# A change to a kernel

A Trainium2 kernel in Tile. Each change is traced through the code before it is run; then its result is given, and at the end why.

## The inputs

From the reference program:

~~~python
D_MODEL = 1024
BATCH = 1
SEQ = 512
DEPTH = 1
HEAD_DIM = 64
FOX_HEADS = 8
NSA_HEADS = 8
NSA_KV_GROUPS = 2
NSA_REP = NSA_HEADS // NSA_KV_GROUPS
CMP_BLOCK = 32
CMP_STRIDE = 16
CMP_HIDDEN = 256
SLC_BLOCK = 64
SLC_TOPK = 16
WINDOW = 512
Q_BLOCK = 128
REL_BUCKETS = 32
REL_MAX_DIST = 128
D_FF = 4 * D_MODEL
RMS_EPS = 1e-6
NEG_INF = -1e30
FORCED_SCORE = 1e4
SCALE = HEAD_DIM ** -0.5
FOX_W = FOX_HEADS * HEAD_DIM
NSA_W = NSA_HEADS * HEAD_DIM
KV_W = NSA_KV_GROUPS * HEAD_DIM
IN_SPLITS = (FOX_W, FOX_W, FOX_W, FOX_HEADS,
             NSA_W, KV_W, KV_W, KV_W, KV_W, KV_W, KV_W, 3 * NSA_HEADS,
             D_MODEL, D_MODEL)
IN_WIDTH = sum(IN_SPLITS)
N_META = 16
BLOCK = 128
PAD = BLOCK - N_META
WINDOW_2 = 128
A_HEADS = 8
A_KV_HEADS = 2
A_HEAD_DIM = 64
B_HEADS = 8
B_HEAD_DIM = 64
B_Q_RANK = 256
B_KV_RANK = 128
IDX_HEADS = 4
IDX_DIM = 64
TOPK_MAX = 256
N_BUCKETS = 32
MAX_DISTANCE = 128
TOTAL_HEADS = A_HEADS + B_HEADS
EPS = 1e-6
NEG = -1e30
def setup_inputs(seed=0):
    out = dict(first_inputs(seed))
    for name, value in second_inputs(seed + 1).items():
        if name != "x":
            out[name + "_2"] = value
    return out
def setup_inputs(seed=0):
    import zlib
    import numpy as np
    out = dict(_drawn_inputs(seed))
    spreads = {}
    factors = {'cmp_pe_k': 4.62,
     'b_gates_2': 8.0,
     'q_norm_g_2': 8.0,
     'kv_norm_g_2': 4.542,
     'idx_k_ln_g_2': 4.916,
     'idx_k_ln_b_2': 8.0,
     'sinks_2': 29.869,
     'rel_bias_2': 2.739,
     'ffn_norm_g_2': 3.489}
    for name, (base, spread) in spreads.items():
        noise = np.random.default_rng([zlib.crc32(name.encode()), seed]).standard_normal(out[name].shape)
        drawn = base * np.exp(spread * noise) if base else spread * noise
        out[name] = jnp.asarray(drawn.astype(out[name].dtype))
    for name, factor in factors.items():
        out[name] = (out[name] * factor).astype(out[name].dtype)
    return out
~~~

## The kernel

This version passes the check below. Parts that the changes do not touch are left out, as marked.

~~~python
from contextlib import ExitStack
import numpy as np
import concourse.bass as bass
import concourse.tile as tile
from concourse import mybir
F32 = mybir.dt.float32
F32R = mybir.dt.float32r
BF16 = mybir.dt.bfloat16
AF = mybir.ActivationFunctionType
OP = mybir.AluOpType
AX = mybir.AxisListType
PSUM = bass.MemoryType.PSUM
DRAM = bass.MemoryType.DRAM
P = 128
T = 512
D = 1024
KD = 8
DH = 64
NMETA = 16
TK = T + NMETA
CPAD = 64
HT = TK // 2
NTAIL = 2
NEG = -1e30
EPS = 1e-6
NF2 = 22
PTS = 384
PTW = 3 * PTS + T
F2_GROUPS = [8, 8, 6]
W_UB, W_ASC, W_UA = 656, 1008, 384
IN1 = {}
_o = 0
for _n, _w in (("fq", 512), ("fk", 512), ("fv", 512), ("fl", 8), ("nq", 512), ("kc", 128), ("vc", 128),
               ("ksl", 128), ("vsl", 128), ("kwn", 128), ("vwn", 128), ("ng", 24), ("ga", 1024), ("gb", 1024)):
    IN1[_n] = (_o, _w)
    _o += _w
IN2 = {}
_o = 0
for _n, _w in (("aq", 512), ("ak", 128), ("av", 128), ("bq", 256), ("bkv", 128), ("iq", 256), ("ik", 64),
               ("iw", 4), ("ga", 1024), ("gb", 1024)):
    IN2[_n] = (_o, _w)
    _o += _w
def interleave(a, b):
    r, k = [], len(a) // len(b)
    for i, x in enumerate(a):
        r.append(x)
        if i % k == k - 1 and i // k < len(b):
            r.append(b[i // k])
    return r
def panel_order():
    o = ["fl", "fq0", "fk0", "fv0", "kc", "fq1", "fk1", "w1k0", "fv1", "w1k1", "vc", "w1k2", "fq2", "w1k3",
         "fk2", "w1v0", "fv2", "w1v1", "fq3", "w1v2", "fk3", "w1v3", "fv3",
         "ksl", "kwn", "vsl", "vwn", "nq0", "nq1"]
    o += ["nq2", "nq3"] + ["brf%d" % m for m in range(4)] + ["ga%d" % m for m in range(8)]
    o += ["gb%d" % m for m in range(8)] + ["brn%d" % m for m in range(4)] + ["wo%d" % m for m in range(8)]
    for g in range(4):
        o += ["fa%d" % (8 * g + i) for i in range(8)] + ["fb%d_%d" % (m, g) for m in range(8)]
# ... lines 58 to 64 stand in the diff
        gu = [c + str(i) for i in range(j, j + n) for c in ("2fg", "2fu")]
        d = ["2fd%d_%d" % (m, g) for m in range(8)]
        keep = ["2fd%d_2" % m for m in range(8)]
        o += interleave(gu, keep[4:]) if g == 2 else gu
        o += interleave(d, keep[:4]) if g == 1 else d if g == 0 else []
        j += n
    return o
ORDER = panel_order()
NPAN = len(ORDER)
def _ktiles(w):
    k, m = w.shape
    return w.reshape(k // P, P, m).transpose(1, 0, 2).reshape(P, -1)
def panel_arrays(a):
    w1, w2 = a["w_in"][0], a["w_in_2"][0]
    def c1(n, s, w):
        return w1[:, IN1[n][0] + s:IN1[n][0] + s + w]
    def c2(n, s, w):
        return w2[:, IN2[n][0] + s:IN2[n][0] + s + w]
    out = {}
    out["fl"] = _ktiles(np.concatenate([c1("fl", 0, 8), c1("ng", 0, 24)], 1))
    for p in range(4):
        for n in ("fq", "fk", "fv", "nq"):
            out[n + str(p)] = _ktiles(c1(n, 128 * p, 128))
    for n in ("kc", "vc", "ksl", "vsl", "kwn", "vwn"):
        out[n] = _ktiles(c1(n, 0, 128))
    for m in range(8):
        out["ga%d" % m] = _ktiles(c1("ga", 128 * m, 128))
        out["gb%d" % m] = _ktiles(c1("gb", 128 * m, 128))
        out["wo%d" % m] = _ktiles(a["w_out"][0][:, 128 * m:128 * m + 128])
        out["2ga%d" % m] = _ktiles(c2("ga", 128 * m, 128))
        out["2gb%d" % m] = _ktiles(c2("gb", 128 * m, 128))
        out["2wo%d" % m] = _ktiles(a["w_out_2"][0][:, 128 * m:128 * m + 128])
        for g in range(4):
            out["fb%d_%d" % (m, g)] = _ktiles(a["w_ff2"][0][1024 * g:1024 * g + 1024, 128 * m:128 * m + 128])
        j = 0
        for g, n in enumerate(F2_GROUPS):
            out["2fd%d_%d" % (m, g)] = _ktiles(a["w_ffn_down_2"][0][128 * j:128 * (j + n), 128 * m:128 * m + 128])
            j += n
    for n, src in (("brf", "w_br_fox"), ("brn", "w_br_nsa"), ("2bra", "w_branch_a_2"), ("2brb", "w_branch_b_2")):
        for m in range(4):
            w = a[src][0]
            out[n + str(m)] = np.concatenate([_ktiles(w[:, 256 * m:256 * m + 128]),
                                              _ktiles(w[:, 256 * m + 128:256 * m + 256])], 1)
    for c in "kv":
        w = a["cmp_w1_" + c][0]
        for q in range(4):
            out["w1%s%d" % (c, q)] = _ktiles(w[512 * q:512 * q + 512])
    wk = a["cmp_w2_k"][0]
    out["w2"] = np.concatenate([_ktiles(np.concatenate([wk, wk], 1)), _ktiles(a["cmp_w2_v"][0])], 1)
    for j in range(32):
        out["fa%d" % j] = _ktiles(a["w_ff1"][0][:, 128 * j:128 * j + 128])
    out["2iq0"], out["2iq1"] = _ktiles(c2("iq", 0, 128)), _ktiles(c2("iq", 128, 128))
    out["2ik"] = _ktiles(w2[:, IN2["ik"][0]:IN2["ik"][0] + 68])
    out["2ak"], out["2av"], out["2bkv"] = _ktiles(c2("ak", 0, 128)), _ktiles(c2("av", 0, 128)), _ktiles(c2("bkv", 0, 128))
    for p in range(4):
        out["2aq%d" % p] = _ktiles(c2("aq", 128 * p, 128))
    for p in range(2):
        out["2bq%d" % p] = _ktiles(c2("bq", 128 * p, 128))
    uq = a["w_uq_2"][0]
    out["2uq"] = np.concatenate([_ktiles(uq[:, 128 * m:128 * m + 128]) for m in range(4)], 1)
    out["2ukv"] = np.concatenate([a["w_uk_2"][0].reshape(P, 512), a["w_uv_2"][0].reshape(P, 512)], 1)
    for j in range(NF2):
        out["2fg%d" % j] = _ktiles(a["w_ffn_gate_2"][0][:, 128 * j:128 * j + 128])
        out["2fu%d" % j] = _ktiles(a["w_ffn_up_2"][0][:, 128 * j:128 * j + 128])
    return out
def _widths():
    w = {n: 1024 for n in ORDER}
    w["fl"] = 256
    w["2ik"] = 8 * 68
    for g, n in enumerate(F2_GROUPS):
        for m in range(8):
            w["2fd%d_%d" % (m, g)] = 128 * n
    return w
WIDTH = _widths()
PV = {}
_o = 0
for _n, _w in (("g_attn", 8), ("g_mlp", 8), ("g_final", 8), ("g2", 8), ("gf2", 8), ("gl2", 8), ("bga", 8), ("bgb", 8),
               ("qn", 2), ("kvn", 1), ("lng", 1), ("lnb", 1), ("bf", 8), ("sink", 8), ("pek", 16), ("pev", 16),
               ("valid", 4)):
    PV[_n] = (_o, _w)
# ... lines 145 to 206 left out
class Prog:
# ... lines 208 to 219 left out
        self.ctx, self.tc, self.I, self.out, self.dbg = ctx, tc, I, out, dbg
# ... lines 221 to 255 left out
    def ps(self, tag, steps=1):
# ... lines 257 to 261 left out
        t = self.pp.tile([P, T], F32, name=self.nm("ps" + tag), tag=tag, bufs=self.psb[tag])
# ... lines 263 to 283 left out
        ps = [x.tensor.name for x in aps if x.space == PSUM]
# ... lines 285 to 399 left out
    def stream(self, gens):
        self.q = list(gens)
# ... lines 402 to 477 left out
            t = self.wpool.tile([P, 1024], F32, name=self.nm("wr"), tag="wr", bufs=self.nwr)
# ... lines 479 to 483 left out
    SPECIAL = ("2ukv",)
# ... lines 485 to 572 left out
        ps = self.ps(tag), self.ps("s")
# ... lines 574 to 582 left out
    def scaled_meta(self, dst, ps, rows=P, M=NMETA):
# ... lines 584 to 591 left out
    def rstd_steps(self, ps, w, n, rows=P, out=None, tmp=None):
# ... lines 593 to 610 left out
        ps = self.ps("t")
        self.nc.tensor.matmul(ps[:, 0:w], self.ones, src, start=True, stop=True)
        return ps[:, 0:w]
    def norm(self, label, n, tiles, out, evac=None, w=T):
# ... lines 615 to 618 left out
            r["ps"] = self.ps("t")[:, 0:w]
            self.nc.tensor.matmul(r["ps"], self.ones, st["sum"], start=True, stop=False)
        def s1():
            self.nc.tensor.matmul(r["ps"], self.ones, st["last"], start=False, stop=True)
        self.chain((label, "sum"), s0, after=tuple(tiles[:-1]) + (("sq", n),))
        steps = [lambda: evac(r["ps"])] if evac else self.rstd_steps(lambda: r["ps"], w, D, out=out)
# ... lines 625 to 681 left out
    def scaled(self, ps, scale=None, R=None, rows=P):
# ... lines 683 to 690 left out
    def q_tile(self, label, scale, ps, put, fox=None, R=None, after=("R",), pool=None):
# ... lines 692 to 715 left out
        self.chain(label, s1, s2, s3, after=after)
    def c_rows(self, label, t, h, r):
        self.chain(label, lambda: self.dma(t[64:68], self.cscr[h, r:r + 4]), after=("fl",))
    def v_tile(self, label, ps, put, meta=None):
# ... lines 720 to 861 left out
        ps = self.ps("d")
# ... lines 863 to 1098 left out
                    st["ps"] = ps = self.ps("s")
# ... lines 1100 to 1114 left out
            pss = st["ps"] = [self.ps("s"), self.ps("s")]
# ... lines 1116 to 1128 left out
                nc.vector.tensor_add(v[0], st["ps"][e][:, 0:256].rearrange("p (i a c) -> p i a c", i=4, a=2), v[1])
# ... lines 1130 to 1157 left out
        after = ("mlpk", "cb", "nq%d" % (2 * g), "nq%d" % (2 * g + 1))
        self.promise(*after)
        self.chain(label, s0, s1, s2, s3, s4, s5, s6, after=after)
    def block1_attention(self):
        nc, tc = self.nc, self.tc
        mm = nc.tensor.matmul
        with ExitStack() as c1:
# ... lines 1165 to 1199 left out
            self.stream([("fl", self.dense_pair(("fl", "fq0"), (self.fl_evac, f0["fq"][0]), (32, P))),
# ... lines 1201 to 1210 left out
            def part(c, q):
                return ("w1%s%d" % (c, q), self.lazy(lambda: self.cmp_part(c, q, blk[c], acc)))
# ... lines 1213 to 1216 left out
            self.stream([("kc", kv("k", kt_k)), fd(f1, "fq"), fd(f1, "fk"), part("k", 0), fd(f1, "fv"), part("k", 1), ("vc", kv("v", kt_v)),
                         part("k", 2), fd(f2, "fq"), part("k", 3), ("mk", self.lazy(lambda: self.cmp_mlp("k", acc))),
                         fd(f2, "fk"), part("v", 0), fd(f2, "fv"), part("v", 1), fd(f3, "fq"), part("v", 2), fd(f3, "fk"), part("v", 3),
                         ("mv", self.lazy(lambda: self.cmp_mlp("v", acc))), fd(f3, "fv"),
# ... lines 1221 to 1241 left out
            ga, gb = {}, {}
# ... lines 1243 to 1251 left out
            q += [("brf%d" % m, self.lazy(lambda m=m: brf(m)), self.heads("of")) for m in range(4)]
# ... lines 1253 to 1292 left out
            q = [("gb%d" % m, self.gate("gb%d" % m, gb, m, pool=self.v)) for m in range(8)]
            q += [("brn%d" % m, self.lazy(lambda m=m: self.branch("brn%d" % m, m, on, "on", ga, gb, lambda k: ("ga%d" % k, "gb%d" % k))))
                  for m in range(4)]
            self.stream(q)
# ... lines 1297 to 1301 left out
    def branch(self, name, m, o, olabel, ga, gb, labels):
# ... lines 1303 to 1306 left out
        def ev(j, ps):
            k = 2 * m + j
            st = {}
            def s1():
                st["t"] = self.tmp()
                nc.vector.tensor_mul(st["t"], gb[k], ps)
# ... lines 1313 to 1321 left out
        yield from self.dense(name, x, 4, ev, sub=2)
# ... lines 1323 to 1331 left out
    def lazy(f):
        yield from f()
# ... lines 1334 to 1336 left out
    def ffn1(self, x, after, last):
# ... lines 1338 to 1374 left out
        for g in range(4):
            self.stream([("a", self.dense("fa%d" % (8 * g + i), self.Xk, KD, ev_a(8 * g + i))) for i in range(8)])
# ... lines 1377 to 1381 left out
            self.stream([("b", self.dense("fb%d_%d" % (m, g), hx(g), 8, ev_b(m, g))) for m in range(8)])
            self.finish()
    def w_out(self, pre, x, after, ready=lambda m: ()):
# ... lines 1385 to 1389 left out
        self.stream([("wo", self.dense(pre + "%d" % m, self.merged_x, 8, ev(m))) for m in range(8)])
# ... lines 1391 to 1504 left out
            st["ps"] = ps = self.ps("t")
# ... lines 1506 to 1593 left out
    def b_kv(self):
        def ev(ps):
# ... lines 1596 to 1613 left out
            self.chain("bkv", *self.meta_cols(st, ps), s4, s5,
# ... lines 1615 to 1617 left out
        yield from self.dense_meta("2bkv", ev)
# ... lines 1619 to 1645 left out
    def b_uq(self):
        def ev(m, ps):
            self.q_tile(("uq", m), 0.125, ps, lambda r: self.qq.__setitem__(m, [x[0] for x in r]), R=self.Rq,
                        after=("Rq",), pool=self.u)
        yield from self.dense("2uq", lambda k: self.bq[k], 2, ev, sub=4)
    def b_ukv(self):
        raw = self.w_get("2ukv")
# ... lines 1653 to 1657 left out
    def b_k(self, p):
        ps = [self.ps("d", 2) for _ in range(2)]
        w = slice(P * p, P * p + P)
        for e in range(2):
            c = slice(HT * e, HT * e + HT)
            self.mm3(ps[e][:, 0:HT], self.uk[0][:, w], self.uk[1][:, w], self.ckT[0][:, c], self.ckT[1][:, c], True, True)
        st = {}
        def parts():
            for hh in range(2):
                for e in range(2):
                    s = slice(64 * hh, 64 * hh + 64)
                    c = slice(HT * e, HT * e + HT)
                    yield st["k"][hh], s, c, ps[e][s, 0:HT]
        def s1():
            st["k"] = [(self.kk(F32R), self.kk(F32R)) for _ in range(2)]
            for (ks, kl), s, c, x in parts():
                self.hi(ks[s, c], x)
        def s2():
            for (ks, kl), s, c, x in parts():
                self.lo(kl[s, c], x, ks[s, c])
            for hh, (ks, kl) in enumerate(st["k"]):
                b, o = 64 * hh, 64 - 64 * hh
                self.dma(ks[o:o + 64], ks[b:b + 64])
                self.dma(kl[o:o + 64], kl[b:b + 64])
            self.bk[p] = st["k"]
        self.chain(("K", p), s1, s2)
    def b_v(self):
        for j in range(5):
            c = slice(0, NMETA) if j == 4 else slice(NMETA + P * j, NMETA + P * j + P)
            n = c.stop - c.start
            ps = self.ps("d", 2)
            self.mm3(ps[0:n], self.ckT[0][:, c], self.ckT[1][:, c], self.uv[0], self.uv[1], True, True)
            src = ps[0:n].rearrange("p (h d) -> p h d", h=8)
            st = {}
            def s1(j=j, src=src, st=st):
                if j == 4:
                    st["v"] = [self.vm[0:NMETA]]
                else:
                    self.bv[j] = st["v"] = [self.v(F32R, (P, 4, P), name="vb") for _ in range(2)]
                for i, v in enumerate(st["v"]):
                    n = 8 // len(st["v"])
                    self.hi(v[:, :, 0:64], src[:, n * i:n * i + n])
            def s2(src=src, st=st):
                for i, v in enumerate(st["v"]):
                    n = 8 // len(st["v"])
                    self.lo(v[:, :, 64:128], src[:, n * i:n * i + n], v[:, :, 0:64])
            self.chain("V", s1, s2)
            yield
# ... lines 1706 to 1870 left out
    def unB_Q(self, u):
        h = u["h"]
        if h % 2 and h < 7:
            self.b_k(h // 2 + 1)
# ... lines 1875 to 1877 left out
    def unB_S(self, i):
        def go(u):
# ... lines 1880 to 1885 left out
            if i == 3 and h == 7:
                self.chain("tail", lambda: None)
# ... lines 1888 to 1934 left out
                    nc.tensor.transpose(pt[0:NMETA, P * k:P * k + P], Pt[:, self.BOFF[k]:self.BOFF[k] + NMETA],
                                        self.ident)
                src = pt[0:NMETA]
                h, l = self.amt[0][0:NMETA], self.amt[1][0:NMETA]
            self.chain((id(u), "T"), lambda: self.hi(h, src), lambda: self.lo(l, src, h))
        return go
    def unB_PV(self, u):
        mm = self.mms
        self.ensure((id(u), "T"))
        h = u["h"]
        g, r = divmod(h, 4)
        hi, lo = u["pt"]
        po = self.ps("o", 2)
        mm(po, self.vm[:, h], self.amt[0], start=True, stop=False)
        mm(po[0:64], self.vm[:, h, 0:64], self.amt[1], start=False, stop=False)
        for j in range(4):
            s = slice(PTS * j + P * j, PTS * j + T)
            vt = self.bv[j][g]
            mm(po[:, P * j:T], vt[:, r], hi[:, s], start=False, stop=False)
            mm(po[0:64, P * j:T], vt[:, r, 0:64], lo[:, s], start=False, stop=j == 3)
        u["done"](po)
    def wa_load(self, h):
        t = self.mpool.tile([P, 256], F32, name=self.nm("wa"), tag="wa", bufs=3)
        self.nc.sync.dma_start(t, self.diagonals(self.v2scr, h, W_UB, 256))
        self.wa[h] = t
    def block2_attention(self):
        nc, tc = self.nc, self.tc
        with ExitStack() as c:
            self.vpool = c.enter_context(tc.tile_pool(name="v2", bufs=1))
            self.apool = c.enter_context(tc.tile_pool(name="a2", bufs=1))
            self.kpool = c.enter_context(tc.tile_pool(name="k2", bufs=1))
            self.mpool = c.enter_context(tc.tile_pool(name="m2", bufs=1))
            self.nv, self.pk = self.nv2, self.pk3
            self.iq, self.ik, self.ak, self.aq, self.av = {}, {}, {}, {}, []
            self.bq, self.qq, self.sc, self.wa, self.bk, self.bv = {}, {}, {}, {}, {}, {}
            self.nbg = self.mpool.tile([P, 16], F32, name="nbg")
            nc.vector.tensor_scalar_mul(self.nbg, self.pv("bga", 0, 16), -1.0)
            self.iw = self.mpool.tile([P, 4, 4], F32, name="iw")
            self.vm = self.mpool.tile([P, 8, P], F32R, name="vm")
            self.avm = self.vm[:, 0:2]
            self.amt = (self.mpool.tile([P, T], F32R, name="amth"), self.mpool.tile([P, T], F32R, name="amtl"))
            for x in (self.vm,) + self.amt:
                nc.gpsimd.memset(x[:].bitcast(F32), 0.0)
            self.mk = self.mpool.tile([P, 1344], BF16, name="mk")
            self.sct = [self.kk() for _ in range(3)]
            self.identb = self.mpool.tile([P, P], BF16, name="identb")
            nc.vector.tensor_copy(self.identb, self.ident)
            self.nsink = self.mpool.tile([P, 8], F32, name="nsink")
            nc.vector.tensor_scalar_mul(self.nsink, self.pv("sink", 0, 8), -1.0)
            oa, oaf, ob, ga, gb = {}, {}, {}, {}, {}
            def bra(m):
                self.ensure("oa")
                def ev(j, ps):
                    k = 2 * m + j
                    t = self.u(name="bra")
                    self.chain(("bra", k), lambda: nc.scalar.copy(t, ps), lambda: self.pieces(
                                   lambda c: nc.gpsimd.tensor_mul(ga[k][:, c], ga[k][:, c], t[:, c]), T),
                               lambda: nc.sync.dma_start(self.gscr[k], ga[k]), after=("2ga%d" % k,))
                yield from self.dense("2bra%d" % m, [oa[k] for k in range(4)], 4, ev, sub=2)
            def gate(c, m, dst):
                k = m + (8 if c == "b" else 0)
                n = "2g%s%d" % (c, m)
                return (n, self.gate(n, dst, m, bias=self.nbg[:, k:k + 1], pool=self.v if k > 13 else self.u))
            def aq(p):
                return ("2aq%d" % p, self.q_proj("2aq%d" % p, 0.125, lambda r: self.aq.__setitem__(p, r)))
            def iq(p):
                return ("2iq%d" % p, self.q_proj("2iq%d" % p, 1.0, lambda r: self.iq.__setitem__(p, r)))
            self.wa_load(0)
            self.wa_load(1)
            self.stream([iq(0), iq(1), ("ik", self.idx_k()), ("ak", self.a_k()), ("av", self.a_v()), aq(0),
                         ("idx", weave(self.idx_all(), self.wv, *[aq(p)[1] for p in (1, 2, 3)],
                                      *[gate("a", m, ga)[1] for m in range(2)]))]
                        + [gate("a", m, ga) for m in range(2, 8)])
            units = []
            for h in range(8):
                units.append(dict(h=h, need=["2aq%d" % (h // 2), "ak", "av"], done=self.o_done(h, oaf, "oaf", False)))
            self.pipeline(units, [(self.unA_S(c), lambda u: [], "s") for c in range(2)],
                          [(self.unA_T(c), lambda u: [(id(u), "S")], "t") for c in range(2)],
                          [(self.unA_PV, lambda u: [(id(u), "T")], "o")])
            self.finish()
# ... lines 2015 to 2026 stand in the diff
                             for i in range(4)],
                          [(self.unB_T(i), lambda u, i=i: [(id(u), "S", min(i, 3))], "t") for i in range(5)],
                          [(self.unB_PV, lambda u: [(id(u), "T"), "V"], "o")])
            self.finish()
            for k in range(8):
                ga[k] = self.u(name="mga")
                nc.sync.dma_start(ga[k], self.gscr[k])
            self.stream([("brb%d" % m, self.lazy(lambda m=m: self.branch("2brb%d" % m, m, ob, "ob", ga, gb,
                                                                        lambda k: (("bra", k), "2gb%d" % k))))
                         for m in range(4)])
            self.finish()
            self.ensure("resid", *[("mg", k) for k in range(8)])
            for p in range(4):
                self.dump("oa", oa[p][0][:], p)
                self.dump("ob", ob[p][0][:], p)
            self.flush()
    def ffn2(self, x, after, last):
        nc = self.nc
        acc, hid, gt = {}, {}, {}
        def ev_g(n):
            def ev(j, ps):
                def s1():
                    gt[n] = self.v(name="gt")
                    nc.vector.tensor_mul(gt[n], ps, self.R)
                def s2():
                    nc.scalar.activation(gt[n], gt[n], AF.Silu)
                self.chain(("g", n), s1, s2, after=("R",))
            return ev
        def ev_u(n):
            def ev(j, ps):
                st = {}
                def s1():
                    nc.vector.tensor_mul(gt[n], gt[n], ps)
                def s2():
                    st["h"] = self.v(F32R, name="hh")
                    self.hi(st["h"][:], gt[n][:])
                def s3():
                    l = self.v(F32R, name="hl")
                    self.lo(l[:], gt[n][:], st["h"][:])
                    hid[n] = (st["h"], l)
                self.chain(("h", n), s1, s2, s3, after=(("g", n),))
            return ev
        def ev_d(m, g):
            def ev(j, ps):
                def s0():
                    acc[m] = self.v(name="acc")
                    nc.scalar.copy(acc[m], ps)
                def s1():
                    nc.vector.tensor_add(acc[m], acc[m], ps)
                def s2():
                    nc.vector.tensor_mul(acc[m], acc[m], self.R)
                    nc.vector.tensor_add(x[m], x[m], acc[m])
                self.chain(("acc", m, g), *[[s0], [s1, s2]][g], after=(("acc", m, g - 1),))
            return ev
        kept = {}
        def keep(m):
            kept[m] = self.w_get("2fd%d_2" % m)
            yield
        keep = [("k", keep(m)) for m in range(8)]
        def half(m, hb, hx):
            cs = slice(hb * T // 2, hb * T // 2 + T // 2)
            ps = self.ps("d")[:, 0:T // 2]
            for k, (a, b) in enumerate(kept[m]):
                h = hx(k)
                self.mm3(ps, a, b, h[0][:, cs], h[1][:, cs], k == 0, k == len(kept[m]) - 1)
                yield
            def s2():
                nc.vector.tensor_mul(acc[m][:, cs], ps, self.R[:, cs])
                nc.vector.tensor_add(x[m][:, cs], x[m][:, cs], acc[m][:, cs])
            self.chain(("x", m, hb), s2, *after(m, hb), after=(("acc", m, 1),))
        jj = 0
        for g, n in enumerate(F2_GROUPS):
            q = []
            for k in range(jj, jj + n):
                q += [("g", self.dense("2fg%d" % k, self.Xk, KD, ev_g(k))),
                      ("u", self.dense("2fu%d" % k, self.Xk, KD, ev_u(k)))]
            if g == 2:
                q = interleave(q, keep[4:])
            self.stream(q)
            self.finish()
# ... lines 2107 to 2116 left out
            self.stream(interleave(q, keep[:4]) if g == 1 else q)
# ... lines 2118 to 2176 left out
        self.pp = ctx.enter_context(tc.tile_pool(name="ps", bufs=1, space=PSUM))
# ... lines 2178 to 2232 left out
~~~

## The check

Each version is built for the chip and then run in the instruction-level simulator with its race detector on. The run must end, and the outputs must be finite and agree with the reference within bounds. A version can fail by a data race, a semaphore race, a deadlock, NaN or inf, wrong values, a read of memory that it has not written, or a refusal by the build. The simulator fills memory that was never written with NaN and refuses most reads of bytes that still belong to an earlier tile. Tile gives a tile its slot at its first write; tiles of one tag take their slots in the order in which the code first writes them, while other ready work may be reordered; a deadlock over slots is found when the kernel is built. The race detector takes semaphore waits and drains, with what follows from them, as order. Queue order serves between TensorE's matmuls and transposes, except in the row-tile case below; on another engine it does not order a compute instruction's write after an earlier compute instruction's read, whatever the distance. It also counts as data races, when nothing orders them, two engines on one PSUM bank and 32-partition quadrant, reads included; two matmuls from different row tiles of one tiling mode into one bank and quadrant; and two Pool instructions in which different Q7 cores both read or both write the same 16 partitions, the cores being counted from each operand's start partition. A wait on an engine's compute instruction covers its earlier compute instructions. Most reads of SBUF or PSUM bytes last written under another tensor's name are refused, padding included.

## Change 1, to the kernel above

~~~diff
--- before.py
+++ after.py
@@ -58,7 +58,7 @@
     o += ["2iq0", "2iq1", "2ik", "2ak", "2av"] + ["2aq%d" % m for m in range(4)]
     o += ["2ga%d" % m for m in range(8)]
     gb = ["2gb%d" % m for m in range(8)]
-    o += ["2bkv", "2bq0", "2bq1"] + ["2bra%d" % m for m in range(4)] + ["2uq", "2ukv"] + gb
+    o += ["2bkv", "2bq0", "2bq1"] + ["2bra%d" % m for m in range(4)] + ["2ukv", "2uq"] + gb
     o += ["2brb%d" % m for m in range(4)] + ["2wo%d" % m for m in range(8)]
     j = 0
     for g, n in enumerate(F2_GROUPS):
@@ -2015,12 +2015,13 @@
             self.osplit(oaf, oa, "oa", lambda p: (("oaf", 2 * p), ("oaf", 2 * p + 1)))
             self.stream([("bkv", self.b_kv()), ("bq0", self.b_q(0)), ("bq1", self.b_q(1))]
                         + [("bra%d" % m, self.lazy(lambda m=m: bra(m))) for m in range(4)]
-                        + [("uq", self.lazy(self.b_uq)), ("ukv", self.lazy(self.b_ukv))])
+                        + [("ukv", self.lazy(self.b_ukv)), (("K", 0), self.lazy(lambda: self.b_k(0) or ())),
+                           ("uq", self.lazy(self.b_uq))])
             self.finish()
             self.ensure("bkv")
             self.promise("tail")
             gbs = [gate("b", m, gb) for m in range(8)]
-            self.stream([gbs[0], (("K", 0), self.lazy(lambda: self.b_k(0) or ())), ("V", self.b_v())] + gbs[1:8 - NTAIL] + [g + (["tail"],) for g in gbs[8 - NTAIL:]])
+            self.stream([gbs[0], ("V", self.b_v())] + gbs[1:8 - NTAIL] + [g + (["tail"],) for g in gbs[8 - NTAIL:]])
             units = [dict(h=h, done=self.o_done(h, ob, "ob")) for h in range(8)]
             self.pipeline(units, [(self.unB_Q, lambda u: ["bkv"], "d")]
                           + [(self.unB_S(i), lambda u: [("uq", u["h"] // 2), ("K", u["h"] // 2), ("tk", 3)], "s")
~~~

### Trace

1. The diff, in order:
- In `panel_order`, `2ukv` moves ahead of `2uq`; both are 1024 wide by `_widths`.
- The first stream in the diff now ends in ukv, `("K", 0)`, uq. This moves a `b_k(0)` call: two PSUM tiles of tag "d", four `kk` tiles, and reads of `self.uk` and `self.ckT`.
- The second stream loses `("K", 0)`; "V" follows `gbs[0]`.

2. Are panels consumed in the order they arrive? Around the edit, `ORDER` reads bkv, bq0, bq1, bra0..3, ukv, uq, 2gb0. The stream takes bkv, bq0, bq1, bra0..3, then `self.w_get("2ukv")`, then nothing for K0, then `dense("2uq", ...)`, then gate b0. `b_k` has no `w_get`. `NPAN` is unchanged, and `panel_arrays` and `WIDTH` are keyed by name. The orders agree for first, middle and last. `SPECIAL` also names 2ukv, not a position. Its handling is on omitted lines.

3. Are `uk` and its halves assigned before `b_k(0)` reads them? `self.lazy(lambda: self.b_k(0) or ())` evaluates `f()` only when the generator is advanced, and it is queued after ukv. `b_k(0)` then reads columns `slice(0, 128)` of both pieces. The assignment is in the omitted tail of `b_ukv`. Before the edit the same item also followed ukv, but a `finish()` and one gate stood between. If the assignment is made directly in the generator, the order suffices. If it were a pending chain, the read could come early; the printed lines do not show such a chain.

4. Is `ckT` ready? It was formerly guarded by `self.ensure("bkv")`, and `b_k(0)` now precedes that line. The chain is `self.chain("bkv", *self.meta_cols(st, ps), s4, s5, ...)`, opened by the first stream item. Between it and K0 stand bq0 and bq1 with 8 K-tiles each, then four bra panels with sub=2 and 4 K-tiles, 32 products in all, then ukv. `bra` also calls `self.ensure("oa")`.
For comparison, `b_uq` reads `self.bq[k]`, from bq chains opened later than bkv, with no ensure on the printed lines. The bkv chain has more steps but starts two panels earlier. The advance rule is on omitted lines, so this is likely, not proved. It remains the riskiest access.

5. PSUM: does `b_k(0)` overfill tag "d"? It takes two tiles with `self.ps("d", 2)`, each [128, 512] fp32, 2048 bytes, one bank. It writes columns 0:264, which is 1056 bytes. Its chain reads them in s1 (`hi`) and s2 (`lo`). The preceding bra3 tiles are read by `nc.scalar.copy(t, ps)`, the first chain step, whose `after` names 2ga labels from an earlier finished stream. Next, uq takes "d" tiles. Formerly b_v took them with the same K chain pending. Each matmul group starts with start True and owns its bank, so no second group's clearing of written bits, which the Trainium skill's PSUM page describes per bank and quadrant, can reach it.

6. Slots of `kk`: K0 requests (hi, lo) twice, four tiles. `sct` holds three, and the next K request is `b_k(1)` from `unB_Q` at h = 1. uq names `pool=self.u`, bra `self.u`, gate b0 `self.u`, and b_v `self.v`. None asks for `kk`, so the K0 request keeps its place among the requests printed. Attention A has already passed its `finish()`.

7. Could live ranges close a cycle over slots? `bq` now stays live past the making of uk and uv, since uq comes later. At the old end of this stream, uk, uv and four heads-pair entries of `qq` were live together; that state still arises. The bq operands have their last reader in uq, which does not need the K0 output. K0 needs ckT and uk only, and uq needs bq and Rq only. No printed edge goes backwards.

8. Are consumers still ordered? `unB_S` names `("uq", h // 2)`, `("K", h // 2)` and `("tk", 3)`. For h = 0 and 1 this is K 0, for h = 7 K 3; `b_k` is called for 1, 2, 3 at h = 1, 3, 5. The label `("K", 0)` is registered before the pipeline. V still follows `ensure("bkv")`. The half-swap DMAs in s2 read `ks` and `kl` after their writes in chain order, and Tile supplies the semaphores.

9. The forecast is a pass. The riskiest access is `self.ckT` in `b_k(0)` ahead of `ensure("bkv")`; the bq, bra and ukv work between is what should have completed the chain. The second risk is uk assignment timing, covered by stream order.

Verdict before the run: it passes the check (chance of passing: 77 in 100).

### Result

The version passed the check. It also gave the right result on a Trainium2 chip.

## Why change 1 passed

A near version deadlocked:

~~~text
DeadlockException: Deadlock detected!
Tile vb_2476_9251 (needed by I-9253, InstTensorCopy from kernel.py::199) is waiting for a slot of tag 'v' of pool 'v2' (bufs=12); all of that tag's slots are held by Rq_2409_9013, bqh_2372_8893, bqh_2385_8945, bql_2373_8894, bql_2386_8946, ukh_2450_9179, ukl_2451_9180, vb_2463_9209, vb_2464_9210, vb_2468_9235, vb_2469_9236, vb_2475_9250.
Tile psd_2486_9279 (needed by I-9280, InstMatmult from kernel.py::199) is waiting for a slot of tag 'd' of pool 'ps' (bufs=3); all of that tag's slots are held by psd_2470_9239, psd_2473_9246, psd_2479_9260.
[cut]
~~~

From that version to this one:

~~~diff
--- before.py
+++ after.py
@@ -2017,10 +2017,10 @@
                         + [("bra%d" % m, self.lazy(lambda m=m: bra(m))) for m in range(4)]
                         + [("ukv", self.lazy(self.b_ukv)), (("K", 0), self.lazy(lambda: self.b_k(0) or ())),
-                           ("V", self.lazy(self.b_v)), ("uq", self.lazy(self.b_uq))])
+                           ("uq", self.lazy(self.b_uq))])
             self.finish()
             self.ensure("bkv")
             self.promise("tail")
             gbs = [gate("b", m, gb) for m in range(8)]
-            self.stream(gbs[0:8 - NTAIL] + [g + (["tail"],) for g in gbs[8 - NTAIL:]])
+            self.stream([gbs[0], ("V", self.b_v())] + gbs[1:8 - NTAIL] + [g + (["tail"],) for g in gbs[8 - NTAIL:]])
             units = [dict(h=h, done=self.o_done(h, ob, "ob")) for h in range(8)]
             self.pipeline(units, [(self.unB_Q, lambda u: ["bkv"], "d")]
~~~

The change could most easily have broken over slots of tag "v" in pool "v2" (`bufs=12`). Moving `2uq` after `2ukv` keeps Rq and the four bq pieces live while ukh and ukl are also live: 1 + 4 + 2 = 7 slots.

`b_v` makes two `self.v(...)` tiles for each of j = 0 to 3, 8 in all. In the near version V stood before uq, so 7 + 8 = 15 tiles were wanted for 12 slots. Its message lists those 7 plus five vb tiles. The tile that waits, vb_2476, is likely the second tile of j = 2. The bq pieces and Rq are used by `b_uq` (`self.bq[k]`, `R=self.Rq`), which was queued behind V, so they could not be freed. The waiting tag "d" tile is likely a consequence: V's chains could not drain their PSUM tiles.

Here `("uq", self.lazy(self.b_uq))` ends the first stream, `self.finish()` follows, and V comes only in the next stream. Five slots can then be released, leaving 2 + 8 = 10. The gates with `k > 13` are 14 and 15, two more v tiles, and they carry "tail". `b_k(0)` takes `kk` tiles, not v tiles. The deciding rule, slots given in code order and held until the last use, comes from the check's text and the message.

The trace in hindsight. The forecast was right. Step 7 came nearest: it saw that bq now outlives the making of uk and that uq does not need K0's output, but it never counted tag "v", where 7 tiles are held before V asks for 8. It also did not credit the placing of V after uq, which is what the near version lacked. Steps 3 and 4 rested on left-out lines, the end of `b_ukv` and the rule by which chains advance. The pass and the chip result settle that uk and `ckT` are ready in this order. Step 6 counted `kk` only.

To carry over. When a producer is moved ahead of another tile's last reader, count per tag the tiles then live together, and check that no later batch of that tag too large for the slots left is queued before the reader that frees them.
